# A change to a kernel

A Trainium2 kernel in raw Bass. Each change is traced through the code before it is run; then its result is given, and at the end why.

## The inputs

From the reference program:

~~~python
D_MODEL = 1024
BATCH = 1
SEQ = 256
DEPTH = 1
HG_HEADS = 4
HG_DK = 128
HG_DV = 128
HG_KEY_WIDTH = HG_HEADS * HG_DK
HG_WIDTH = HG_HEADS * HG_DV
HG_CHUNK = 64
MB_HEADS = 8
MB_DH = 64
MB_WIDTH = MB_HEADS * MB_DH
MB_BLOCK = 256
MB_TOPK = 3
MB_QCHUNK = 16
REL_BUCKETS = 32
REL_MAX_DIST = 128
N_GROUPS = 4
EXPERTS_PER_GROUP = 8
N_EXPERTS = N_GROUPS * EXPERTS_PER_GROUP
TOP_K = 2
EXPERT_HIDDEN = 512
MOE_BLOCK = 128
DN_ALPHA = (2.0 * DEPTH) ** 0.25
DN_BETA = (8.0 * DEPTH) ** -0.25
NORM_EPS = 1e-5
IN_SIZES = (HG_KEY_WIDTH, HG_KEY_WIDTH, HG_WIDTH, HG_WIDTH, MB_WIDTH, MB_WIDTH, MB_WIDTH, D_MODEL, D_MODEL)
IN_COLS = sum(IN_SIZES)
DEPTH_2 = 2
FOX_HEADS = 8
FOX_HEAD_DIM = 64
DIFF_HEADS = 4
DIFF_HEAD_DIM = 64
DIFF_V_DIM = 2 * DIFF_HEAD_DIM
FOX_WIDTH = FOX_HEADS * FOX_HEAD_DIM
DIFF_WIDTH = DIFF_HEADS * DIFF_V_DIM
MIX_WIDTH = FOX_WIDTH + DIFF_WIDTH
D_FF = 2816
Q_BLOCK = 128
ROPE_THETA = 10000.0
FFN_RES_WEIGHT = 0.5
IN_COLS_2 = int(sum(IN_SPLITS))
def setup_inputs(seed=0):
    out = dict(first_inputs(seed))
    for name, value in second_inputs(seed + 1).items():
        if name != "x":
            out[name + "_2"] = value
    return out
def setup_inputs(seed=0):
    import zlib
    import numpy as np
    out = dict(_drawn_inputs(seed))
    spreads = {}
    factors = {'lb_logits': 3.875,
     'hg_norm_g': 2.798,
     'rel_bias': 3.114,
     'b_group': 4.058,
     'b_expert': 4.35,
     'ffn1_norm_2': 4.287,
     'lambda_q1_2': 4.528,
     'diff_subln_2': 17.005,
     'ffn2_norm_2': 5.815,
     'final_norm_2': 7.493,
     'mix_norm_2': 2.973,
     'lambda_q2_2': 3.714,
     'lambda_k2_2': 3.305}
    for name, (base, spread) in spreads.items():
        noise = np.random.default_rng([zlib.crc32(name.encode()), seed]).standard_normal(out[name].shape)
        drawn = base * np.exp(spread * noise) if base else spread * noise
        out[name] = __import__('jax').numpy.asarray(drawn.astype(out[name].dtype))
    for name, factor in factors.items():
        out[name] = (out[name] * factor).astype(out[name].dtype)
    return out
~~~

## The kernel

This version passes the check below. Parts that the changes do not touch are left out, as marked.

~~~python
import math
from contextlib import ExitStack
import numpy as np
import concourse.bass as bass
from concourse import mybir
F32 = mybir.dt.float32
F32R = mybir.dt.float32r
I32 = mybir.dt.int32
ALU = mybir.AluOpType
ACT = mybir.ActivationFunctionType
AX = mybir.AxisListType
P = 128
T = 256
TT = T // P
D = 1024
KB = D // P
# ... lines 17 to 20 left out
DH = 64
BUCKETS = 32
# ... lines 23 to 28 left out
LAYERS = 2
D_FF = 2816
CHUNKS = D_FF // P
EPS = 1e-5
# ... lines 33 to 43 left out
T_BLOCKS = 36
# ... lines 45 to 47 left out
WIN = 32
# ... lines 49 to 63 left out
LAYER_UNITS = len(MIX_ORDER)
LOCAL = T
SEEN = (slice(0, P), slice(P, 3 * P))
# ... lines 67 to 75 left out
    at, out = 0, {}
# ... lines 77 to 80 left out
PAIRS = KB // 2
# ... lines 82 to 84 left out
def projection_units():
    blocks = [("t", i) for i in range(0, T_BLOCKS, 2)]
# ... lines 87 to 105 left out
class Chain:
# ... lines 107 to 112 left out
    def mark(self, instruction):
        instruction.then_inc(self.sem, 1)
        self.n += 1
    def wait(self):
        self.eng.wait_ge(self.sem, self.n)
# ... lines 118 to 122 left out
def program(nc, x_in, first_w, moe_w, layer_w, consts_in, late_in, iota_in, params_in, rows_in, b_v_in, out):
    ctx = ExitStack()
    with ctx:
        def sb(name, shape, dt=F32):
            return ctx.enter_context(nc.sbuf_tensor(name, shape, dt))
# ... lines 128 to 137 left out
        def S(name):
            if name not in sems:
                sems[name] = ctx.enter_context(nc.semaphore(name))
            return sems[name]
# ... lines 142 to 147 left out
        params = sb("params", [P, p_n])
# ... lines 149 to 151 left out
        x_t = sb("x_t", [P, KB, T])
        h_t = sb("h_t", [P, KB, T])
        sq = sb("sq", [P, KB, T])
        stat = sb("stat", [P, 4, T])
        vtok = sb("vtok", [P, TT, D])
        probs = sb("probs", [P, 4, TT, T])
        probs_t = sb("probs_t", [P, 2, TT, T])
        small = sb("small", [P, 4, 4, TT])
        meta = sb("meta", [1, 2 * EXPERTS], I32)
# ... lines 161 to 166 stand in the diff
        decays = sb("decays", [P, 2, 4 * NSUB])
        forget_w = sb("forget_w", [P, KB, 8])
        r_tok = sb("r_tok", [P, TT])
        AREA = 13824
        SPLIT = 2 * (KB + 3) * T
        area, hi_front, _, lo_front, hi_back, lo_back, _, h_hi, h_lo, hid_hi, hid_lo = overlaid(
            "area", [P, AREA], 0,
            {"hi_front": (4, T), "skip_front": (8, T), "lo_front": (4, T), "hi_back": (4, T), "lo_back": (4, T),
             "skip_back": (AREA - SPLIT - 24 * T,),
             "h_hi": (KB, T), "h_lo": (KB, T), "hid_hi": (3, T), "hid_lo": (3, T)}, 0)
# ... lines 177 to 192 left out
        mq, mk, grow, bias = one["mq"], one["mk"], one["grow"], one["bias"]
# ... lines 194 to 224 left out
        ps = [ctx.enter_context(nc.psum_tensor(f"bank{i}", [P, 512], F32)) for i in range(8)]
# ... lines 226 to 261 left out
        def param(name, i, n=1, parts=P):
            at = p_at[name][0] + i
            return params[0:parts, at:at + n]
# ... lines 265 to 270 left out
        def norm_gain(value, b):
            if value > 3 * LAYERS:
                return param("final", b)
            return gain((value - 1) // 3, ("ffn1", "mix", "ffn2")[(value - 1) % 3], b)
# ... lines 275 to 280 left out
        GATE_BANKS = ((0, 1, 2, 3), MIXED_BANKS)
        PROJECT_BANKS = (0, 1, 6, 0, 1, 0, 1, 0, 1, 0, 1, 0)
# ... lines 283 to 318 left out
        first_bias = negb_tile[:, 4:12]
        ones, ident = const("ones"), const("ident")
# ... lines 321 to 324 left out
        def _(sp):
# ... lines 326 to 367 left out
            for q in range(LAYERS * LAYER_SLOTS):
# ... lines 369 to 375 left out
                for i in PARTNERS_AFTER.get(n - MIX_AT, ()):
                    pair = slice(2 * i, 2 * i + 2)
                    sp.wait_ge(S("qk_read"), PAIRED * layer + i + 1)
                    for b in range(P // 32):
                        to, of = slice(32 * b, 32 * b + 32), slice(32 * (b ^ 1), 32 * (b ^ 1) + 32)
                        sp.dma_start(partner[to, pair, :], qk[of, pair, :]).then_inc(partner_landed[i % 2], 16)
            for p in range(PAIRS):
                pair = slice(2 * p, 2 * p + 2)
                sp.wait_ge(S("h_made"), 2 * p + 2)
                sp.dma_start(out[:, pair, :], h_t[:, pair, :]).then_inc(S("stored"), 16)
            sp.wait_ge(S("stored"), 16 * PAIRS)
        @block.gpsimd
        def _(pool):
            own = Chain(pool, S("pool_own"))
            pool.memset(h_t[:], 0.0).then_inc(S("band_p_zero"), 1)
# ... lines 391 to 399 left out
            pool.dma_start(bias, src).then_inc(S("bias_loaded"), 16)
# ... lines 401 to 408 left out
            def normalised(layer, n):
                pool.wait_ge(S("pair_recip_ready"), 8 * layer + n + 1)
                first = 2 * (n % 2)
                for unit in (first, first + 1):
# ... lines 413 to 415 left out
                    if n < 4 and unit == first:
                        own.mark(m)
                if n < 4:
                    own(m)
                    a, b = seen[:, first, :], seen[:, first + 1, :]
                    m = pool.tensor_tensor(b, b, a, ALU.add)
# ... lines 422 to 428 stand in the diff
                pool.wait_ge(S("x_updates"), PAIRS * (n - 1) + 2)
                pool.tensor_tensor(h_t[:, 0:2, :], x_t[:, 0:2, :], x_t[:, 2:4, :], ALU.add)\
                    .then_inc(S("x_by_pool"), 1)
            def scaled(layer, f):
                for c in range(CHUNKS):
# ... lines 434 to 436 left out
                    pool.tensor_tensor(sg, sg, stat[:, 3, :], ALU.mult).then_inc(S("silu_scaled"), 1)
            attention()
            pool.wait_ge(S("x_updates"), 2)
            own(pool.tensor_tensor(h_t[:, 0:2, :], x_t[:, 0:2, :], x_t[:, 2:4, :], ALU.add))
            pool.wait_ge(S("x_updates"), 3)
            own(pool.tensor_tensor(h_t[:, 0:2, :], h_t[:, 0:2, :], x_t[:, 4:6, :], ALU.add))
            pool.tensor_tensor(h_t[:, 0, :], h_t[:, 0, :], h_t[:, 1, :], ALU.add).then_inc(S("x_by_pool"), 1)
            pool.wait_ge(S("wide_done"), PAIRS)
            pool.dma_start(iota, iota_in).then_inc(S("iota_loaded"), 16)
            pool.wait_ge(S("sum_ready"), 2)
# ... lines 447 to 450 left out
            for p in range(PAIRS):
                pair = slice(2 * p, 2 * p + 2)
                by = stat[:, 1:2, :].to_broadcast([P, 2, T])
                own.mark(pool.tensor_tensor(x_t[:, pair, :], h_t[:, pair, :], by, ALU.mult))
            own.wait()
            for k in range(KB):
                m = pool.tensor_scalar(x_t[:, k, :], x_t[:, k, :], param("ln1_b", k), None, ALU.add)
            m.then_inc(S("x_by_pool"), 1)
            front_folded(2)
# ... lines 460 to 466 stand in the diff
                    normalised(layer, n)
                squares_folded(3 * layer + 3)
                scaled(layer, 1)
        @block.tensor
        def _(pe):
            def half(bank, i, parts=P):
                return ps[bank][0:parts, i * T:(i + 1) * T]
            def spread_factor(bank, n):
                pe.wait_ge(S("factor_ready"), n + 1)
                for j in range(TT):
                    m = pe.matmul(ps[bank][:, T + j * P:T + (j + 1) * P], r_tok[:, j:j + 1].to_broadcast([P, P]), ident,
                                  start=True, stop=True)
                m.then_inc(S("factor_spread"), 1)
            def second_norm_sums():
                keep_clock(7)
                pe.wait_ge(S("folded"), 3)
# ... lines 483 to 497 stand in the diff
            def product(out_ap, a_hi, a_lo, b_hi, b_lo, start, stop, **flags):
                pe.matmul(out_ap, a_hi, b_hi, start=start, stop=False, **flags)
                pe.matmul(out_ap, a_hi, b_lo, start=False, stop=False, **flags)
                return pe.matmul(out_ap, a_lo, b_hi, start=False, stop=stop, **flags)
            def score(n):
# ... lines 503 to 506 left out
                for j in range(TT):
                    for unit in range(2):
                        rows_of = slice(DH * unit, DH * (unit + 1))
                        last = pe.matmul(ps[2 + unit][:, SEEN[j]], mq[rows_of, n, j * P:(j + 1) * P],
                                         mk[rows_of, n, 0:(j + 1) * P], start=True, stop=True)
                last.then_inc(S("score_done"), 1)
            def turn(n):
# ... lines 514 to 516 left out
                for unit in range(2):
                    for i in range(3):
                        last = pe.transpose(ps[6 + unit][:, i * P:(i + 1) * P],
                                            seen[:, 2 * (n % 2) + unit, i * P:(i + 1) * P], ident)
                last.then_inc(S("turned"), 1)
            def values(n):
# ... lines 523 to 528 left out
                for i in range(TT):
                    for unit in range(2):
                        at = 512 + (2 * n + unit) * DH
                        last = pe.matmul(ps[5][DH * unit:DH * (unit + 1), i * P:T], vtok[:, i, at:at + DH],
                                         seen_t[:, unit, i * T:(i + 1) * T - i * P], start=i == 0, stop=i == TT - 1,
                                         skip_group_check=True)
                last.then_inc(S("o_ready"), 1)
            pe.wait_ge(S("x_loaded"), 16)
            def diagonal(d):
                pe.wait_ge(S("band_p_ready"), d + 1)
                for h in range(HG_HEADS):
                    last = pe.matmul(ps[4][WIN * h:WIN * (h + 1), 0:T], const("one_row")[:, WIN - 1 - d:2 * WIN - 1 - d],
                                     band_p[:, d % 2, h, :], start=d == 0, stop=d == SUB - 1)
                last.then_inc(S("band_done"), 1)
            def turn_band():
                pe.wait_ge(S("band_rows_ready"), 1)
                for j in range(TT):
                    last = pe.transpose(ps[4][:, j * P:(j + 1) * P], band_rows[:, j * P:(j + 1) * P], ident)
                last.then_inc(S("band_turned"), 1)
            def level(m):
# ... lines 549 to 554 left out
                for h in range(HG_HEADS):
                    if m == 3:
                        last = pe.matmul(ps[7][:, h * P:(h + 1) * P], k_hg[:, h, 0:P], q_hg[:, h, P:T],
                                         start=True, stop=True)
                    for j in range(TT if m < 3 else 0):
                        late_t = q_hg[:, h, j * P:(j + 1) * P].rearrange("p (c two l) -> p c two l", two=2, l=n)[:, :, 1, :]
                        at = (2 * h + j) * (P // 2)
                        last = pe.matmul(ps[(2, 3, 6)[m]][:, at:at + P // 2].rearrange("p (c l) -> p c l", l=n),
                                         k_hg[:, h, j * P:(j + 1) * P], late_t, start=True, stop=True)
                last.then_inc(S("level_done"), 1)
            def hg_out():
# ... lines 566 to 568 left out
                for h in range(HG_HEADS):
                    bank = 4 + h // 2
                    pe.matmul(half(bank, h % 2), vtok[:, 0, h * P:(h + 1) * P], hg_scores[:, h, 0:2, :],
                              start=True, stop=False, skip_group_check=True)
                    last = pe.matmul(ps[bank][:, h % 2 * T + P:(h % 2 + 1) * T], vtok[:, 1, h * P:(h + 1) * P],
                                     hg_scores[:, h, 2, :], start=False, stop=True, skip_group_check=True)
                last.then_inc(S("hg_o_ready"), 1)
            def hg_sums():
                pe.wait_ge(S("hg_sq_ready"), 1)
                for n in range(HG_HEADS * TT):
                    last = pe.matmul(ps[3][:, n:n + 1], sq[:, n // 2, n % 2 * P:(n % 2 + 1) * P], ones[:, 0:1],
                                     start=True, stop=True)
                last.then_inc(S("hg_sum_ready"), 1)
            def hg_factors():
                pe.wait_ge(S("factor_ready"), 1)
                for n in range(HG_HEADS * TT):
                    last = pe.matmul(ps[6 + n // 4][:, n % 4 * P:(n % 4 + 1) * P],
# ... lines 586 to 742 left out
            def squares_summed(i):
                pe.wait_ge(S("folded"), i + 1)
                for k in (4 * i, 4 * i + 1):
                    for j in range(TT):
                        m = pe.matmul(ps[1][:, j:j + 1], sq[:, k, j * P:(j + 1) * P], ones[:, 0:1],
                                      start=k == j == 0, stop=k == 5, skip_group_check=True)
                return m
# ... lines 750 to 759 left out
            for j in range(TT):
                for k in range(KB):
                    last = pe.transpose(ps[4 + 2 * j + k // 4][:, k % 4 * P:(k % 4 + 1) * P],
# ... lines 763 to 782 left out
            def combine(start, told=None):
                for side in range(2):
                    for g in range(GROUP):
# ... lines 786 to 788 left out
                        if told and side:
                            m.then_inc(S(told), 1)
# ... lines 791 to 855 left out
                    expert(turn, held)
            for held in range(LAST_EXPERTS):
                expert(ROUNDS, held)
# ... lines 859 to 867 stand in the diff
                               start, stop, **flags)
            def block_ready(value, k):
                pe.wait_ge(S("h_ready"), FIRST_H + KB * (value - 1) + k + 1)
            def swiglu(layer, f):
# ... lines 872 to 874 left out
                def gate_up(c):
                    q, bank = at + c, GATE_BANKS[f][c % 4]
                    pe.wait_ge(S("lo_a_ready"), FIRST_SPLIT + q + 1)
                    if c >= 4:
                        pe.wait_ge(S("hid_made"), first_chunk + c - 3)
                    order = [(side, k) for side in range(2) for k in range(KB)]
# ... lines 881 to 887 stand in the diff
                    m.then_inc(S("a_used"), 1)
                def down(c):
                    q, n = at + c, first_chunk + c
                    pe.wait_ge(S("lo_b_ready"), ffn_slots(q))
                    pe.wait_ge(S("hid_made"), n + 1)
                    for j in range(KB):
                        m = weight_product(half(4 + j // 2, j % 2), q, (2 * KB + j) * P, hid_hi[:, n % 3, :],
                                           hid_lo[:, n % 3, :], start=c == 0 and j % 2 == 0, stop=c == CHUNKS - 1,
                                           skip_group_check=True)
# ... lines 897 to 907 left out
            def mixer(layer):
# ... lines 909 to 915 left out
                def project(u):
                    q, bank = at + u, PROJECT_BANKS[u]
# ... lines 918 to 999 left out
                def values(n):
# ... lines 1001 to 1004 left out
                    for i in range(TT):
                        of = slice(i * T, (i + 1) * T - i * P)
                        if n < 4:
                            m = pe.matmul(ps[6][:, i * P:T], vtok[:, i, 512 + n * P:512 + (n + 1) * P],
                                          pair_t[n % 2][:, 0, of], start=i == 0, stop=i == TT - 1,
                                          skip_group_check=True)
                        else:
                            for unit in range(2):
                                cols = (2 * (n - 4) + unit) * DH
                                m = pe.matmul(ps[6][DH * unit:DH * (unit + 1), i * P:T], vtok[:, i, cols:cols + DH],
                                              pair_t[n % 2][:, unit, of], start=i == 0, stop=i == TT - 1,
                                              skip_group_check=True)
# ... lines 1017 to 1033 left out
                def out_part(k):
                    q, side = at + LAYER_UNITS + k // 2, k % 2
# ... lines 1036 to 1039 left out
                    for j in range(KB):
# ... lines 1041 to 1044 left out
                        m = weight_product(half(MIXED_BANKS[j // 2], j % 2), q, (side * KB + j) * P,
                                           h_hi[:, k, :], h_lo[:, k, :], start=k == 0 and j % 2 == 0, stop=k == KB - 1,
                                           skip_group_check=True)
# ... lines 1048 to 1096 left out
                    out_part(k)
            for layer in range(LAYERS):
                swiglu(layer, 0)
# ... lines 1100 to 1106 stand in the diff
                                         start=k == j == 0, stop=k == KB - 1, skip_group_check=True)
            last.then_inc(S("sum_ready"), 1)
            spread_factor(4, 3)
        @block.scalar
        def _(act):
            own = Chain(act, S("act_own"))
            def root(name, value, out_ap, in_ap, told):
                act.wait_ge(S(name), value)
                act.activation(out_ap, in_ap, ACT.Sqrt).then_inc(S(told), 1)
            def squares(waited, value):
                for p in range(PAIRS):
                    act.wait_ge(S(waited), PAIRS * (value - 1) + p + 1)
# ... lines 1119 to 1133 stand in the diff
                    for j in range(TT):
                        p = seen[:, unit, SEEN[j]]
                        m = act.activation(p, p, ACT.Exp, bias=small[:, unit, 1, j:j + 1],
# ... lines 1137 to 1152 left out
            for k in range(KB):
                act.copy(wide_hi(k), x_t[:, k, :]).then_inc(S("h_hi_ready"), 1)
            act.wait_ge(S("lb_shifted"), 1)
            act.activation(lbs[:, 4:12], lbs[:, 4:12], ACT.Exp).then_inc(S("lb_exp"), 1)
# ... lines 1157 to 1178 left out
            def evacuate(u):
# ... lines 1180 to 1186 left out
                bank = unit_bank(u)
# ... lines 1188 to 1190 left out
                for side in range(2 if what == "t" else 0):
# ... lines 1192 to 1200 left out
                    elif b < 16:
                        m = act.activation(mq[:, b - 12, :], src, ACT.Identity, bias=lbs[:, 8 + b:9 + b],
                                           scale=DH ** -0.5)
# ... lines 1204 to 1214 left out
            def hg_hi(i):
                act.wait_ge(S("hg_normed"), i + 1)
                pair = slice(2 * i, 2 * i + 2)
# ... lines 1218 to 1290 left out
            for k in range(4):
                act.activation(h_t[:, k, :], x_t[:, k, :], ACT.Copy, scale=param("ln1_g", k)).then_inc(S("router_in"), 1)
# ... lines 1293 to 1300 left out
            act.copy(stat[:, 1, :], ps[1][:, T:2 * T]).then_inc(S("router_in"), 1)
            act.wait_ge(S("x_tok_done"), 1)
            for j in range(TT):
                for i in range(2):
                    m = act.activation(vtok[:, j, i * 512:(i + 1) * 512], ps[4 + 2 * j + i][:, :], ACT.Copy,
                                       scale=r_tok[:, j:j + 1])
# ... lines 1307 to 1311 left out
            with act.Fori(0, EXPERTS) as e:
# ... lines 1313 to 1315 left out
                with act.Fori(0, passes) as w:
# ... lines 1317 to 1321 left out
                    act.activation(two["sg"], ps[0][:, 0:P], ACT.Silu).then_inc(S("moe_silu"), 1)
# ... lines 1323 to 1328 left out
            act.copy(lbs[:, 0:1], lbs[:, 4:5]).then_inc(S("moe_done"), 1)
# ... lines 1330 to 1340 left out
            def square(p):
                pair = slice(2 * p, 2 * p + 2)
                act.activation(sq[:, pair, :], x_t[:, pair, :], ACT.Square).then_inc(S("sq_ready"), 1)
            def tokens_hi(value, q_before):
                for p in range(PAIRS):
                    act.wait_ge(S("x_updates"), PAIRS * (1 + value) + p + 1)
# ... lines 1347 to 1350 left out
                    for k in (2 * p, 2 * p + 1):
                        act.activation(h_hi[:, k, :], x_t[:, k, :], ACT.Copy, scale=norm_gain(value, k))\
                            .then_inc(S("h_hi_ready"), 1)
                    square(p)
            def norm_root(value, function):
                root("var_ready", 3 + value, stat[:, 0, :], stat[:, 1, :], "std_ready")
                act.activation(lbs[:, 1:2], lbs[:, 4:5], function)
            def table_for_root():
                act.activation(lbs[:, 1:2], lbs[:, 4:5], ACT.Sqrt)
            def swiglu(layer, f):
                at = LAYER_SLOTS * layer + FFN2_AT * f
# ... lines 1362 to 1375 stand in the diff
                    sg = gated[:, n % 2, :]
                    act.activation(sg, sg, ACT.Silu).then_inc(S("silu_done"), 1)
                    if c:
# ... lines 1379 to 1384 stand in the diff
                def evacuate(u):
                    slot_at = sum(is_ffn(n) or n % LAYER_SLOTS != FFN2_AT - 1 for n in range(at + u + 1))
                    act.wait_ge(S("a_used"), slot_at)
                    i = int(MIX_ORDER[u][1])
                    for j in range(TT):
                        m = act.activation(vtok[:, j, i * VCOLS:(i + 1) * VCOLS],
                                           ps[PROJECT_BANKS[u]][:, j * T:(j + 1) * T], ACT.Copy, scale=r_tok[:, j:j + 1])
# ... lines 1392 to 1412 left out
                def mixed_hi(lo, hi):
                    act.copy(h_hi[:, lo:hi, :], h_t[:, lo:hi, :]).then_inc(S("mix_hi_ready"), 1)
# ... lines 1415 to 1425 left out
                act.activation(ffs[:, 4, :, :], ffs[:, 2, :, :], ACT.Ln, bias=1.0).then_inc(S("forget_log"), 1)
# ... lines 1427 to 1468 left out
                hi_a(at + 15)
                act.wait_ge(S("pair_out"), PAIRED * layer + 8)
# ... lines 1471 to 1484 stand in the diff
                swiglu(layer, 1)
            table_for_root()
            for p in range(PAIRS):
                act.wait_ge(S("x_updates"), PAIRS * (2 + 3 * LAYERS) + p + 1)
                square(p)
            root("var_ready", 4 + 3 * LAYERS, r_tok[:], r_tok[:], "std_ready")
        @block.vector
        def _(dve):
            own = Chain(dve, S("dve_own"))
            tt, ts, stt = dve.tensor_tensor, dve.tensor_scalar, dve.scalar_tensor_tensor
            def over(a, n, where=1):
                v = a.unsqueeze(where)
                return v.to_broadcast([*v.shape[:where], n, *v.shape[where + 1:]])
# ... lines 1498 to 1526 left out
            def update(value, p, x_by, by, banks=(4, 5, 6, 7)):
# ... lines 1528 to 1533 left out
                m.then_inc(S("x_updates"), 1)
# ... lines 1535 to 1548 left out
            def rms_factor(value):
                dve.wait_ge(S("sum_ready"), 4 + value)
                ts(stat[:, 1, :], ps[4][:, 0:T], 1.0 / D, EPS, ALU.mult, ALU.add).then_inc(S("var_ready"), 1)
# ... lines 1552 to 1564 stand in the diff
                if q >= LAYERS * LAYER_SLOTS:
                    return
                dve.wait_ge(S("hi_a_ready"), FIRST_SPLIT + q + 1)
                m = tt(lo_of(q)[:, cols], ring[:, PLACES[q % len(PLACES)], cols], hi_of(q)[:, cols].bitcast(F32),
                       ALU.subtract)
                if cols.stop == part_a.stop:
                    m.then_inc(S("lo_a_ready"), 1)
            def lo_b(q):
                dve.wait_ge(S("hi_b_ready"), ffn_slots(q))
                tt(lo_of(q)[:, part_b], ring[:, PLACES[q % len(PLACES)], part_b], hi_of(q)[:, part_b].bitcast(F32),
                   ALU.subtract).then_inc(S("lo_b_ready"), 1)
            def factor_of_tokens(bank, sums, n):
                dve.wait_ge(S("sum_ready"), sums)
                ts(r_tok[:], ps[bank][:, 0:TT], 1.0 / D, EPS, ALU.mult, ALU.add).then_inc(S("var_ready"), 1)
# ... lines 1579 to 1584 stand in the diff
                dve.wait_ge(S("x_by_pool"), 3)
                tt(h_t[:, 0:2, :], h_t[:, 0:2, :], h_t[:, 2:4, :], ALU.add).then_inc(S("folded"), 1)
                lo_a(0, slice(0, D))
                dve.wait_ge(S("sum_ready"), 3)
                for p in range(PAIRS):
                    pair = x_t[:, 2 * p:2 * p + 2, :]
                    stt(pair, over(ps[0][:, 0:T], 2), -1.0 / D, pair, ALU.mult, ALU.add).then_inc(S("centred"), 1)
# ... lines 1592 to 1598 stand in the diff
                dve.wait_ge(S("std_ready"), 3)
                dve.reciprocal(r_tok[:], r_tok[:]).then_inc(S("factor_ready"), 1)
# ... lines 1601 to 1613 stand in the diff
                tt(wide_lo(k), x_t[:, k, :], wide_hi(k).bitcast(F32), ALU.subtract).then_inc(S("h_ready"), 1)
            dve.wait_ge(S("params_loaded"), 16)
            l0, l1 = param("lb", 0, 4), param("lb", 4, 4)
            own(tt(lbs[:, 0:4], l0, l1, ALU.max))
            tt(lbs[:, 4:8], l0, lbs[:, 0:4], ALU.subtract)
            tt(lbs[:, 8:12], l1, lbs[:, 0:4], ALU.subtract).then_inc(S("lb_shifted"), 1)
# ... lines 1620 to 1631 stand in the diff
            dve.tensor_copy(bias_row[:, 0:T], ps[5][0:8, 0:T]).then_inc(S("bias_row_ready"), 1)
            split_lo(3)
            dve.wait_ge(S("proj_read"), 4)
            for h in range(HG_HEADS):
                ts(f_hg[:, h, :], f_hg[:, h, :], lbs[:, 16 + h:17 + h], lbs[:, 12 + h:13 + h], ALU.mult, ALU.add)
                m = ts(k_hg[:, h, :], k_hg[:, h, :], lbs[:, 16 + h:17 + h], None, ALU.mult)
# ... lines 1638 to 1687 left out
            def attended_lo(n):
                dve.wait_ge(S("h_hi_ready"), KB + n + 1)
                tt(ab_lo(4 + n), attended[:, n, :], ab_hi(4 + n).bitcast(F32), ALU.subtract).then_inc(S("h_ready"), 1)
# ... lines 1691 to 1695 left out
            def hg_variance():
                dve.wait_ge(S("hg_sum_ready"), 1)
                ts(diff_stat, ps[3][:, 0:8], 1.0 / P, EPS, ALU.mult, ALU.add).then_inc(S("var_ready"), 1)
            def hg_reciprocal():
                dve.wait_ge(S("std_ready"), 1)
                dve.reciprocal(diff_stat, diff_stat).then_inc(S("factor_ready"), 1)
            def hg_norm(i):
                if i == 0:
                    dve.wait_ge(S("factor_spread"), 1)
                    own.wait()
                pair = slice(2 * i, 2 * i + 2)
                tt(h_t[:, pair, :], grow[:, pair, :], halves(6 + i), ALU.mult).then_inc(S("hg_normed"), 1)
            def hg_lo(i):
                dve.wait_ge(S("h_hi_ready"), KB + PAIRS + i + 1)
                pair = slice(2 * i, 2 * i + 2)
# ... lines 1711 to 1807 left out
            for p in range(PAIRS):
                pair = x_t[:, 2 * p:2 * p + 2, :]
# ... lines 1810 to 1857 left out
            tt(second, top2, top1, ALU.subtract).then_inc(S("second_shifted"), 1)
# ... lines 1859 to 1874 left out
            ts(passes, const("ones", EXPERTS), cnt[:, 1:2], None, ALU.add).then_inc(S("counts_ready"), 1)
# ... lines 1876 to 1885 left out
            own.wait()
# ... lines 1887 to 1921 left out
            def layer_constants(layer):
                at = late_at["forget"][0] + KB * 8 * layer
                gains = params[:, p_at["layers"][0] + l_n * layer + l_at["mix"][0]:][:, 0:KB]
                tt(forget_w[:], three["late"][:, at:at + KB * 8].rearrange("p (k h) -> p k h", k=KB),
                   over(gains, 8, 2), ALU.mult).then_inc(S("forget_w_ready"), 1)
                for i in range(2):
                    m = tt(lams[0:DH, i:i + 1], gain(layer, "lam", 2 * i)[0:DH], gain(layer, "lam", 2 * i + 1)[0:DH],
                           ALU.mult)
                m.then_inc(S("lam_ready"), 1)
                tt(lams[:, 5:6], gain(layer, "subln", 0), lam_init(layer, 1), ALU.mult)
# ... lines 1932 to 1940 stand in the diff
                    sg, hid = gated[:, n % 2, :], hidden[:, n % 2, :]
                    tt(sg, ps[bank][:, 0:T], stat[:, 3, :], ALU.mult).then_inc(S("gate_scaled"), 1)
                    if f == 0 and c == 4:
# ... lines 1944 to 1946 left out
                    own(tt(hid, sg, ps[bank][:, T:2 * T], ALU.mult))
                    own(dve.tensor_copy(hid_hi[:, n % 3, :], hid))
                    tt(hid_lo[:, n % 3, :], hid, hid_hi[:, n % 3, :].bitcast(F32), ALU.subtract)\
# ... lines 1950 to 1955 stand in the diff
                def evacuate(u):
                    dve.wait_ge(S("a_used"), sum(n % LAYER_SLOTS != FFN2_AT - 1 for n in range(at + u + 1)))
                    n = 2 * HEADS_AT.index(MIX_ORDER[u])
                    tt(qk[:, n:n + 2, :], halves(PROJECT_BANKS[u]), stat[:, 2:4, :], ALU.mult)\
                        .then_inc(S("qk_read"), 1)
                def rope(i):
                    dve.wait_ge(partner_landed[i % 2], 4 * 16 * (2 * layer + i // 2 + 1))
                    pair, other = qk[:, 2 * i:2 * i + 2, :], partner[:, 2 * i:2 * i + 2, :]
                    own.mark(tt(other, other, over(late("sin"), 2), ALU.mult))
                    own(tt(pair, pair, over(late("cos"), 2), ALU.mult))
                    tt(pair, pair, other, ALU.add).then_inc(S("rope_done"), 1)
# ... lines 1967 to 1996 left out
                def diff_variance():
                    dve.wait_ge(S("od_sum_ready"), layer + 1)
                    ts(diff_stat, ps[7][:, 0:8], 1.0 / P, EPS, ALU.mult, ALU.add).then_inc(S("od_var_ready"), 1)
                def diff_reciprocal():
                    dve.wait_ge(S("od_std_ready"), layer + 1)
                    dve.reciprocal(diff_stat, diff_stat).then_inc(S("od_recip_ready"), 1)
                def diff_norm(i):
                    dve.wait_ge(S("od_factors"), 2 * layer + i + 1)
                    pair = slice(2 * i, 2 * i + 2)
# ... lines 2006 to 2014 left out
                ts(stat[:, 2, :], stat[:, 3, :], DH ** -0.5, None, ALU.mult).then_inc(S("r_ready"), 1)
# ... lines 2016 to 2021 left out
                dve.tensor_copy(r_tok[:], ps[5][:, 0:TT]).then_inc(S("r_tok_ready"), 1)
# ... lines 2023 to 2029 left out
                own.wait()
                stt(ffs[:, 1, :, :], z, -1.0, z, ALU.mult, ALU.min).then_inc(S("forget_shifted"), 1)
# ... lines 2032 to 2115 left out
    half = BUCKETS // 2
# ... lines 2117 to 2165 left out
    at = {}
# ... lines 2167 to 2169 left out
        at[name] = slice(first, first + n)
        first += n
    early, later = ("q", "f", "g"), ("mq", "mk", "ga", "gb")
    blocks = slots(flat(*[sub_blocks(w[:, at[n]]) for n in ("q", "f", "mq", "mk", "g", "ga", "gb")]), T_BLOCKS // 3)
# ... lines 2174 to 2213 left out
    params = np.concatenate([
        b_in, columns(i["lb_logits"][0]), columns(i["lb_logits"][1]), columns(i["hg_norm_g"][0]),
        columns(i["ln1_g"][0]), columns(i["ln1_b"][0]), columns(i["ln2_g"][0]), columns(i["ln2_b"][0]),
        rel, columns(i["final_norm_2"]), *per_layer], axis=1)
# ... lines 2218 to 2238 left out
~~~

## The check

Each version is built for the chip and then run in the instruction-level simulator with its race detector on. The run must end, and the outputs must be finite and agree with the reference within bounds. A version can fail by a data race, a semaphore race, a deadlock, NaN or inf, wrong values, a read of memory that it has not written, or a refusal by the build. The simulator fills memory that was never written with NaN and refuses most reads of bytes that still belong to an earlier tile.

## Change 1, to the kernel above

~~~diff
--- before.py
+++ after.py
@@ -161,6 +161,9 @@
         lbs = sb("lbs", [P, 24])
         negb_tile = sb("negb", [P, 12])
         negb = negb_tile[:, 0:4]
+        norm_cols = sb("norm_cols", [P, 4 * KB + 2])
+        gain_squared, gain_bias, gain_first, bias_squared = (norm_cols[:, KB * i:KB * (i + 1)] for i in range(4))
+        bias_sum, bias_mean = norm_cols[:, 4 * KB:4 * KB + 1], norm_cols[:, 4 * KB + 1:4 * KB + 2]
         lams = sb("lams", [P, 8])
         ffs = sb("ffs", [P, 6, TT, 8])
         band = sb("band", [P, 8, SUB])
@@ -422,7 +425,7 @@
                 m.then_inc(S("pair_probs_ready"), 1)
             def squares_folded(value):
                 for i in range(2):
-                    pool.wait_ge(S("sq_ready"), PAIRS * (1 + value) + 2 * i + 2)
+                    pool.wait_ge(S("sq_ready"), PAIRS * value + 2 * i + 2)
                     a, b = sq[:, 4 * i:4 * i + 2, :], sq[:, 4 * i + 2:4 * i + 4, :]
                     pool.tensor_tensor(a, a, b, ALU.add).then_inc(S("sq_folded"), 1)
             def front_folded(n):
@@ -460,7 +463,8 @@
             pool.wait_ge(S("x_updates"), 2 * PAIRS)
             pool.dma_start(three["late"], late_in).then_inc(S("late_loaded"), 16)
             for layer in range(LAYERS):
-                squares_folded(3 * layer + 1)
+                if layer:
+                    squares_folded(3 * layer + 1)
                 scaled(layer, 0)
                 squares_folded(3 * layer + 2)
                 for n in range(PAIRED):
@@ -483,15 +487,27 @@
                 for b in range(2):
                     last = pe.matmul(half(0, 0), ones, h_t[:, b, :], start=b == 0, stop=b == 1)
                 last.then_inc(S("sum_ready"), 1)
-                keep_clock(9)
-                for i, k in enumerate((0, 1, 4, 5)):
-                    if i % 2 == 0:
-                        pe.wait_ge(S("folded"), 4 + i // 2)
-                    for j in range(TT):
-                        last = pe.matmul(ps[1][:, j:j + 1], sq[:, k, j * P:(j + 1) * P], ones[:, 0:1],
-                                         start=i == j == 0, stop=k == 5, skip_group_check=True)
+                for p in range(PAIRS):
+                    pe.wait_ge(S("centred"), PAIRS + p + 1)
+                    for k in (2 * p, 2 * p + 1):
+                        pe.matmul(half(5, 0), gain_bias[:, k:k + 1].to_broadcast([P, P]), x_t[:, k, :],
+                                  start=k == 0, stop=k == KB - 1)
+                keep_clock(1)
+                for i in range(2):
+                    pe.wait_ge(S("folded"), 4 + i)
+                    for k in (4 + 2 * i, 5 + 2 * i):
+                        for j in range(TT):
+                            last = pe.matmul(ps[1][:, j:j + 1], h_t[:, k, j * P:(j + 1) * P], ones[:, 0:1],
+                                             start=i == j == 0 and k == 4, stop=k == KB - 1, skip_group_check=True)
                 last.then_inc(S("sum_ready"), 1)
+                def weighted_squares(blocks):
+                    for k in blocks:
+                        pe.matmul(half(4, 0), gain_squared[:, k:k + 1].to_broadcast([P, P]), sq[:, k, :],
+                                  start=k == 0, stop=k == KB - 1)
+                weighted_squares(range(2))
                 spread_factor(1, 2)
+                weighted_squares(range(2, KB))
+                pe.matmul(ps[6][:, 0:1], ones, bias_sum, start=True, stop=True).then_inc(S("sum_ready"), 1)
             def keep_clock(n, bank=3):
                 for _ in range(n):
                     pe.matmul(half(bank, 0), ident, consts[:, 0:T], start=True, stop=True)
@@ -859,9 +875,8 @@
             pe.wait_ge(S("moe_done"), 1)
             combine(False, "wide_done")
             second_norm_sums()
-            keep_clock(4)
             def norm_sum(value):
-                pe.wait_ge(S("sq_summed"), value)
+                pe.wait_ge(S("sq_summed"), value - 1)
                 pe.matmul(half(4, 0), ones, sq[:, 0, :], start=True, stop=True).then_inc(S("sum_ready"), 1)
             def weight_product(out_ap, q, at, b_hi, b_lo, start, stop, **flags):
                 return product(out_ap, hi_of(q)[:, at:at + P], lo_of(q)[:, at:at + P], b_hi, b_lo,
@@ -881,7 +896,7 @@
                     for side, k in sorted(order, key=lambda n: n[1]) if c == 0 else order:
                         if c == 0 and side == 0:
                             block_ready(value, k)
-                        if c == 1 and side == 1 and k == 0:
+                        if value > 1 and c == 1 and side == 1 and k == 0:
                             norm_sum(value)
                         m = weight_product(half(bank, side), q, (side * KB + k) * P, h_hi[:, k, :], h_lo[:, k, :],
                                            start=side == k == 0, stop=k == KB - 1, skip_group_check=True)
@@ -1100,7 +1115,7 @@
                 mixer(layer)
                 swiglu(layer, 1)
             for p in range(PAIRS):
-                pe.wait_ge(S("sq_ready"), PAIRS * (2 + 3 * LAYERS) + p + 1)
+                pe.wait_ge(S("sq_ready"), PAIRS * (1 + 3 * LAYERS) + p + 1)
                 for k in (2 * p, 2 * p + 1):
                     for j in range(TT):
                         last = pe.matmul(ps[4][:, j:j + 1], sq[:, k, j * P:(j + 1) * P], ones[:, 0:1],
@@ -1119,15 +1134,6 @@
                     settled(act)
                     pair = slice(2 * p, 2 * p + 2)
                     act.activation(sq[:, pair, :], x_t[:, pair, :], ACT.Square).then_inc(S("sq_ready"), 1)
-            def layer_norm_tail(n, b, told, on=None):
-                root("var_ready", n + 1, r_tok[:], r_tok[:], "std_ready")
-                for k in range(KB):
-                    act.wait_ge(S("scaled"), 4 + k + 1)
-                    if on:
-                        on(k)
-                    m = act.activation(x_t[:, k, :], x_t[:, k, :], ACT.Identity, bias=param(b, k))
-                    if k % 2:
-                        m.then_inc(S(told), 1)
             def exponents(n):
                 act.wait_ge(S("negmax_ready"), n + 1)
                 for unit in range(2 * (n % 2), 2 * (n % 2) + 2):
@@ -1362,14 +1368,16 @@
                 value = 3 * layer + 1 + 2 * f
                 if at:
                     tokens_hi(value, at - 1)
-                else:
-                    for p in range(PAIRS):
-                        act.wait_ge(S("x_updates"), PAIRS * (1 + value) + p + 1)
-                        square(p)
-                table_for_root()
+                    table_for_root()
                 hi_a(at + 2)
                 hi_b(at)
-                norm_root(value, ACT.Silu)
+                if at:
+                    norm_root(value, ACT.Silu)
+                else:
+                    act.wait_ge(S("var_ready"), 4)
+                    act.activation(stat[:, 0, :], stat[:, 1, :], ACT.Sqrt, bias=bias_mean, scale=1.0 / D)\
+                        .then_inc(S("std_ready"), 1)
+                    act.activation(lbs[:, 1:2], lbs[:, 4:5], ACT.Silu)
                 for c in range(CHUNKS):
                     n = CHUNKS * (2 * layer + f) + c
                     act.wait_ge(S("gate_scaled"), n + 1)
@@ -1379,6 +1387,14 @@
                         hi_a(at + c + 2)
                     if c < CHUNKS - 1:
                         hi_b(at + c + 1)
+                    if not at and c < PAIRS:
+                        second_norm_made(c)
+            def second_norm_made(p):
+                act.wait_ge(S("scaled"), 4 + KB + p + 1)
+                for k in (2 * p, 2 * p + 1):
+                    m = act.activation(x_t[:, k, :], x_t[:, k, :], ACT.Identity, scale=param("ln2_g", k),
+                                       bias=param("ln2_b", k))
+                m.then_inc(S("x_updates"), 1)
             def mixer(layer):
                 at = LAYER_SLOTS * layer + MIX_AT
                 value = 3 * layer + 2
@@ -1471,14 +1487,15 @@
                 mixed_hi(7, 8)
                 hi_a(at + 16)
                 hi_a(at + 17)
-            def normed_hi(k):
-                act.activation(h_hi[:, k, :], x_t[:, k, :], ACT.Identity, scale=norm_gain(1, k),
-                               bias=first_bias[:, k:k + 1]).then_inc(S("h_hi_ready"), 1)
             hi_a(0)
             hi_a(1)
             table_for_root()
             squares("centred", 2)
-            layer_norm_tail(2, "ln2_b", "x_updates", normed_hi)
+            root("var_ready", 3, r_tok[:], r_tok[:], "std_ready")
+            for k in range(KB):
+                act.wait_ge(S("scaled"), 4 + k + 1)
+                act.activation(h_hi[:, k, :], h_t[:, k, :], ACT.Identity, bias=first_bias[:, k:k + 1])\
+                    .then_inc(S("h_hi_ready"), 1)
             for layer in range(LAYERS):
                 swiglu(layer, 0)
                 mixer(layer)
@@ -1552,13 +1569,15 @@
                 dve.wait_ge(S("std_ready"), 3 + value)
                 return dve.reciprocal(stat[:, 3, :], stat[:, 0, :])
             def squares_summed(value):
-                dve.wait_ge(S("sq_folded"), 2 * value)
+                dve.wait_ge(S("sq_folded"), 2 * value - 2)
                 own(tt(sq[:, 0:2, :], sq[:, 0:2, :], sq[:, 4:6, :], ALU.add))
                 tt(sq[:, 0, :], sq[:, 0, :], sq[:, 1, :], ALU.add).then_inc(S("sq_summed"), 1)
             def tokens_lo(value, k):
                 dve.wait_ge(S("h_hi_ready"), FIRST_H + KB * (value - 1) + k + 1)
                 if value == 1:
-                    dve.wait_ge(S("x_updates"), 2 * PAIRS + k // 2 + 1)
+                    stt(h_lo[:, k, :], h_t[:, k, :], first_bias[:, k:k + 1], h_hi[:, k, :].bitcast(F32),
+                        ALU.add, ALU.subtract).then_inc(S("h_ready"), 1)
+                    return
                 stt(h_lo[:, k, :], x_t[:, k, :], norm_gain(value, k), h_hi[:, k, :].bitcast(F32),
                     ALU.mult, ALU.subtract).then_inc(S("h_ready"), 1)
             def lo_a(q, cols=part_a):
@@ -1579,6 +1598,8 @@
                 dve.wait_ge(S("std_ready"), n + 1)
                 dve.reciprocal(r_tok[:], r_tok[:]).then_inc(S("factor_ready"), 1)
                 dve.wait_ge(S("factor_spread"), min(n, 3) + 1)
+            def half_of(bank):
+                return ps[bank][:, 0:T]
             def second_norm():
                 dve.wait_ge(S("x_updates"), 2 * PAIRS)
                 own(tt(h_t[:, 2:4, :], x_t[:, 4:6, :], x_t[:, 6:8, :], ALU.add))
@@ -1592,7 +1613,7 @@
                 for i in range(2):
                     dve.wait_ge(S("sq_ready"), PAIRS + 2 * i + 2)
                     a, b = sq[:, 4 * i:4 * i + 2, :], sq[:, 4 * i + 2:4 * i + 4, :]
-                    tt(a, a, b, ALU.add).then_inc(S("folded"), 1)
+                    tt(h_t[:, 4 + 2 * i:6 + 2 * i, :], a, b, ALU.add).then_inc(S("folded"), 1)
                 lo_a(0, slice(D, PART_A * P))
                 dve.wait_ge(S("sum_ready"), 4)
                 ts(r_tok[:], ps[1][:, 0:TT], 1.0 / D, EPS, ALU.mult, ALU.add).then_inc(S("var_ready"), 1)
@@ -1601,13 +1622,26 @@
                 lo_a(1, slice(0, D))
                 dve.wait_ge(S("factor_spread"), 3)
                 for k in range(KB):
-                    stt(x_t[:, k, :], x_t[:, k, :], param("ln2_g", k), ps[1][:, T:2 * T], ALU.mult, ALU.mult)\
+                    stt(h_t[:, k, :], x_t[:, k, :], gain_first[:, k:k + 1], ps[1][:, T:2 * T], ALU.mult, ALU.mult)\
                         .then_inc(S("scaled"), 1)
                     if k >= 2:
                         tokens_lo(1, k - 2)
+                own.mark(dve.tensor_copy(stat[:, 2, :], ps[1][:, T:2 * T]))
                 tokens_lo(1, KB - 2)
                 tokens_lo(1, KB - 1)
                 lo_a(1, slice(D, PART_A * P))
+            def first_factor():
+                dve.wait_ge(S("sum_ready"), 5)
+                own(ts(bias_mean, ps[6][:, 0:1], 1.0 / D, EPS, ALU.mult, ALU.add))
+                own(tt(stat[:, 1, :], stat[:, 2, :], half_of(4), ALU.mult))
+                own(stt(stat[:, 1, :], half_of(5), 2.0, stat[:, 1, :], ALU.mult, ALU.add))
+                tt(stat[:, 1, :], stat[:, 1, :], stat[:, 2, :], ALU.mult).then_inc(S("var_ready"), 1)
+                lo_a(2)
+                dve.wait_ge(S("std_ready"), 4)
+                own(dve.reciprocal(stat[:, 3, :], stat[:, 0, :]))
+                for p in range(PAIRS):
+                    pair = x_t[:, 2 * p:2 * p + 2, :]
+                    tt(pair, pair, over(stat[:, 2, :], 2), ALU.mult).then_inc(S("scaled"), 1)
             dve.wait_ge(S("x_loaded"), 16)
             for k in range(KB):
                 dve.wait_ge(S("h_hi_ready"), k + 1)
@@ -1620,12 +1654,18 @@
             ts(negb, param("b_in", 4, 4), -1.0, None, ALU.mult)
             at = p_at["layers"][0] + l_at["ffn1"][0]
             tt(negb_tile[:, 4:12], param("ln2_b", 0, KB), params[:, at:at + KB], ALU.mult)
+            tt(gain_squared, param("ln2_g", 0, KB), param("ln2_g", 0, KB), ALU.mult)
+            tt(gain_bias, param("ln2_g", 0, KB), param("ln2_b", 0, KB), ALU.mult)
+            tt(gain_first, param("ln2_g", 0, KB), params[:, at:at + KB], ALU.mult)
+            own.mark(tt(bias_squared, param("ln2_b", 0, KB), param("ln2_b", 0, KB), ALU.mult))
             dve.wait_ge(S("lb_exp"), 1)
             own(tt(lbs[:, 0:4], lbs[:, 4:8], lbs[:, 8:12], ALU.add))
             own(dve.reciprocal(lbs[:, 8:12], lbs[:, 0:4]))
             own(tt(lbs[:, 12:16], lbs[:, 4:8], lbs[:, 8:12], ALU.mult))
             own(ts(lbs[:, 16:20], lbs[:, 12:16], -1.0, 1.0, ALU.mult, ALU.add))
             ts(lbs[:, 20:24], param("b_in", 12, 4), DH ** -0.5, None, ALU.mult).then_inc(S("lb_ready"), 1)
+            own.wait()
+            dve.tensor_reduce(bias_sum, bias_squared, AX.X, ALU.add)
             split_lo(1)
             split_lo(2)
             dve.wait_ge(S("bias_row_done"), 1)
@@ -1932,9 +1972,12 @@
             def swiglu(layer, f):
                 at = LAYER_SLOTS * layer + FFN2_AT * f
                 value = 3 * layer + 1 + 2 * f
-                squares_summed(value)
-                lo_a(at + 2)
-                own(rms_factor(value))
+                if at:
+                    squares_summed(value)
+                    lo_a(at + 2)
+                    own(rms_factor(value))
+                else:
+                    first_factor()
                 for c in range(CHUNKS):
                     n, bank = CHUNKS * (2 * layer + f) + c, GATE_BANKS[f][c % 4]
                     dve.wait_ge(S("a_used"), sum(i % LAYER_SLOTS != FFN2_AT - 1 for i in range(at + c + 1)))
@@ -1950,6 +1993,8 @@
                         .then_inc(S("hid_made"), 1)
                     if c:
                         lo_a(at + c + 2)
+                if not at:
+                    dve.wait_ge(S("x_updates"), 3 * PAIRS)
             def mixer(layer):
                 at = LAYER_SLOTS * layer + MIX_AT
                 value = 3 * layer + 2
~~~

### Trace

1. The hunks, in order.
- `norm_cols` [P, 34] F32 is added with six column views.
- Pool: `sq_ready` thresholds fall by PAIRS, and `squares_folded(1)` is dropped.
- PE `second_norm_sums`: new sums go to banks 5, 4 and 6, bank 1 sums now come from `h_t`, and there is one new `sum_ready` increment. `keep_clock(4)` goes.
- PE: `norm_sum` waits one lower and is skipped for value 1. The final `sq_ready` wait falls by PAIRS.
- ACT: `layer_norm_tail` and `normed_hi` go. `h_hi` comes from `h_t`, the first swiglu has its own root, and `second_norm_made` is added.
- DVE: `sq_folded` wait −2, new `tokens_lo(1)`, folds into `h_t`, `stat[:, 2, :]` copy, `first_factor`, column constants, `bias_sum`, and a wait on `x_updates` 3*PAIRS.

2. Algebra. With c centred, r the reciprocal and g, b from ln2, the normed token is c·r·g + b. Its squared sum is r²Σg²c² + 2rΣgbc + Σb². `first_factor` forms r·bank4, then 2·bank5 plus that, then times r. ACT takes Sqrt with `scale=1.0 / D` and `bias=bias_mean`, which is Σb²/D + EPS. The expansion agrees. The projection operand is `h_t` = c·(g·ffn1)·r, plus `first_bias` = b·ffn1, which matches the old scale and bias on x.

3. Who writes the columns before their first read? After `params_loaded`, DVE writes `gain_squared`, `gain_bias`, `gain_first` and `bias_squared`; the last is marked. The later `own(...)` calls and `own.wait()` cover that mark before `tensor_reduce(bias_sum, bias_squared, AX.X, ALU.add)`. PE reads them after `folded`/`centred` increments by later DVE instructions, and the Trainium skill states the VectorE queue is strict FIFO. DVE's own first read of `gain_first` follows many waits on ACT and PE that themselves wait for later DVE work. The reduce's argument order cannot be compared with another printed call; nothing printed contradicts it.

4. `folded` and bank 1. Two earlier increments come from the first norm; `h_t[:, 0:2]` is the third, so the loop waits for 4 and 5. For i=0 DVE writes `h_t[:, 4:6]` and PE reads k=4,5; for i=1 it is `6:8` and k=6,7. `start` is true only at i=j=0, k=4. By the skill's rule that clears the bank's bits, so column j=1 overwrites at k=4 and adds afterwards. `stop` falls at k=7. The sum covers all eight blocks. Were old readers of `h_t[4:8]` still active? PE's precede the expert combine on PE, and DVE's updates follow `wide_done`; Pool's `tensor_tensor` into `x_t` reads `h_t` too, and DVE waits for `x_by_pool` 3, raised behind Pool's `own.wait()`, before these folds.

5. Banks 5, 4, 6. DVE's `update` reads banks 4–7, then `second_norm` runs and raises `folded` 3, which PE waits for first. So the new writes follow those reads. Bank 5: k=0 starts, k=7 stops, with each pair waiting `centred` PAIRS+p+1 (5, 6, 7, 8). Bank 4: k=0,1, then `spread_factor(1, 2)` on bank 1, then k=2..7. No other `start` touches bank 4 in between, so its partial survives. Bank 6 is a single matmul, increment 5 of `sum_ready`. DVE reads all three after `wait_ge(S("sum_ready"), 5)`, and matmuls finish in program order. `down(0)` rewrites banks 4–7 only after `hid_made`, which DVE raises after `first_factor`.

6. Does gate chunk 1 collide with DVE reading bank 1? The last such read is `tensor_copy(stat[:, 2, :], ps[1][:, T:2 * T])`. It precedes `tokens_lo(1, KB - 2)` and `tokens_lo(1, KB - 1)` on DVE, and PE's chunk 0 waits for `h_ready` at k=7 before chunk 1 starts. Closed by `block_ready(value, k)`.

7. Is `sq` intact for `weighted_squares`? The fold no longer writes in place. PE has waited `folded` 5, and DVE raised that after `sq_ready` 2*PAIRS. The next ACT squares belong to value 2, behind `x_updates` 3*PAIRS+p+1, far after `sum_ready` 5. Closed.

8. `h_t`, `h_hi`, `h_lo`. The stt loop overwrites `h_t[0:2]` after `sum_ready` 3 and `h_t[4:8]` after `sum_ready` 4. ACT reads block k after `scaled` 4+k+1. DVE's `tokens_lo(1, k)` waits for ACT's `h_hi_ready`, so its own write of `h_t[k]` has completed too. The removed `x_updates` wait guarded an in-place ACT rewrite that no longer occurs here.

9. `x_t`. PE reads it for bank 5, DVE for `h_t`, ACT for squares. DVE's scaling by r follows `sum_ready` 5 and the earlier `sq_ready` waits. ACT's `second_norm_made(p)` waits `scaled` 4+KB+p+1: 13, 14, 15, 16, exactly the four new increments. It raises `x_updates` from 8 to 12. Could DVE's later update mix its increments with these? `dve.wait_ge(S("x_updates"), 3 * PAIRS)` comes before the mixer, so increments stay ordered and updated data is seen.

10. `stat`. The copy of r is marked; `own(ts(bias_mean, ...))` then waits for that mark before row 2 is read. Both row 1 intermediates use `own`. The final one raises `var_ready` 4, matching ACT. ACT raises `std_ready` 4, matching DVE, and the row 3 reciprocal is waited for before gating. Pool uses row 3 only in the silu path behind gating.

11. Counts. `sum_ready` stays 5 after value 1, so `rms_factor(2)` waiting for 6 holds. `sq_folded` for value 2 waits 2, the first two folds. `sq_summed` waits value−1 = 1. `sq_ready` for value 2: 8+2, 8+4, total 12. Last: 4*(1+6)+4=32, which equals 4*(2+6) produced. Layer 1's first swiglu has nonzero `at`, so it keeps the general path and Pool's `if layer:` agrees.

12. Deadlock? DVE raises `var_ready` 4, then `lo_a(2)` waits for `hi_a(2)`, which ACT issues before waiting `var_ready`. PE's gate 0 needs only `h_ready` and slot splits. `spread_factor` waits `factor_ready` 3, raised from bank 1 sums already signalled. ACT's new waits in chunks 0..3 depend on DVE work placed before the gate loop. No cycle shows. Inner waits of `hi_a` are left out, but its place in the order is unchanged.

13. Operand legality. Each new DVE op has at most one PSUM tensor; the broadcast column as stationary operand has the same form as `r_tok`; ACT bias and scale are [P, 1] columns. `norm_cols` itself holds 136 bytes per partition; the total cannot be formed.

14. No fault follows from the printed lines. The riskiest access is the DVE rescaling of `x_t` in place, closed by `sum_ready` 5 on one side and by `x_updates` 3*PAIRS on the other. The forecast is that the version passes, with small doubt from unseen waits and the memory total.

Verdict before the run: it passes the check (chance of passing: 86 in 100).

### Result

The version passed the check. It also gave the right result on a Trainium2 chip.

## Why change 1 passed

A near version failed with a data race:

~~~text
RaceCondition: Single-core race (core 0)
READ(stat) without proper synchronization with prior op WRITE(stat) which is DVE instruction #525, but this READ is only synchronized with DVE instructions through #523.
Prior Instruction I-14197 : DVE TensorCopy out=[dt.float32@stat_set+512:[[1024, 128], [1, 256]]] in=[dt.float32@bank1_set+256:[[512, 128], [1, 256]]]  update:S[dve_own]++1
Current Instruction I-14207 : DVE TensorTensor out=[dt.float32@stat_set+256:[[1024, 128], [1, 256]]] in=[dt.float32@stat_set+512:[[1024, 128], [1, 256]], dt.float32@bank4_set:[[512, 128], [1, 256]]] op=AluOpType.mult  update:S[dve_own]++1
~~~

From that version to this one:

~~~diff
--- before.py
+++ after.py
@@ -1633,5 +1633,5 @@
             def first_factor():
                 dve.wait_ge(S("sum_ready"), 5)
-                own.mark(ts(bias_mean, ps[6][:, 0:1], 1.0 / D, EPS, ALU.mult, ALU.add))
+                own(ts(bias_mean, ps[6][:, 0:1], 1.0 / D, EPS, ALU.mult, ALU.add))
                 own(tt(stat[:, 1, :], stat[:, 2, :], half_of(4), ALU.mult))
                 own(stt(stat[:, 1, :], half_of(5), 2.0, stat[:, 1, :], ALU.mult, ALU.add))
~~~

The tightest place is `stat[:, 2, :]`. DVE writes it with `own.mark(dve.tensor_copy(stat[:, 2, :], ps[1][:, T:2 * T]))`, which increments `dve_own` but does not wait. `first_factor` later reads it on the same engine in `own(tt(stat[:, 1, :], stat[:, 2, :], half_of(4), ALU.mult))`.

The line between that keeps it right is `own(ts(bias_mean, ...))`. `own(...)` marks and then waits (its body is left out, but its uses show it). The wait is for every mark so far, the copy's included, so the multiply starts behind the copy's completion.

The near version had `own.mark(ts(bias_mean, ...))`: one more increment, no wait. Its message names exactly this pair: the copy, I-14197, is DVE #525, while the multiply, I-14207, is synchronized only through #523. `wait_ge(S("sum_ready"), 5)` there waits on PE and did not cover the copy.

The rule comes from the message and from the Trainium skill's Vector engine page: the pipeline drain does not make a same-engine read-after-write safe. That page also measured one intervening DVE op removing the stale read; here several ops stand between, so harm from the near version on a chip is not shown (not run).

The trace in hindsight. The forecast was right. Step 10 decided it: it names the marked copy and the `own(ts(bias_mean, ...))` that waits for it before row 2 is read, the very wait the near version lacked.

One false step. Step 13 says "ACT bias and scale are [P, 1] columns"; the new Sqrt uses the immediate `scale=1.0 / D`, with only its bias a column.

The other counts recompute: `centred` 5 to 8, `scaled` 13 to 16, `x_updates` 8 to 12, `sq_ready` 32, 136 bytes.

Step 12 rested partly on the left-out inside of `hi_a`, step 13 on an SBUF total that cannot be formed. The pass settles both for this build, and the chip run gave the right result.

To carry over. When a value produced by a marked, unwaited DVE instruction is read later by DVE, find between them what covers it, such as a waiting call on that same chain; a wait on another engine's semaphore need not cover it, unless that engine itself waited for this or later DVE work.
